# A change to a kernel

A Trainium2 kernel in raw Bass. Each change is traced through the code before it is run; then its result is given, and at the end why.

## The inputs

From the reference program:

~~~python
D_MODEL = 1024
BATCH = 1
SEQ = 256
DEPTH = 1
DEC_BATCH = 8
DEC_SEQ = 4
PAST_LEN = 2048
PAGE_SIZE = 128
MIX_WIDTH = D_MODEL
GDN_HEADS = 4
GDN_DK = 128
GDN_DV = MIX_WIDTH // 2 // GDN_HEADS
GLA_HEADS = 4
GLA_DK = 64
GLA_DV = (MIX_WIDTH - GDN_HEADS * GDN_DV) // GLA_HEADS
GLA_GATE_RANK = 16
GLA_GATE_NORMALIZER = 16.0
CONV_WIDTH = 4
CHUNK = 64
N_EXPERTS = 32
TOP_K = 4
D_FF = D_MODEL
SWIGLU_LIMIT = 7.0
SWIGLU_ALPHA = 1.702
MOE_BLOCK = 128
RMS_EPS = 1e-6
L2_EPS = 1e-6
GDN_QK_W = GDN_HEADS * GDN_DK
GDN_V_W = GDN_HEADS * GDN_DV
GDN_CONV_CH = 2 * GDN_QK_W + GDN_V_W
GLA_QK_W = GLA_HEADS * GLA_DK
GLA_V_W = GLA_HEADS * GLA_DV
IN_SPLITS = (GDN_CONV_CH, GDN_V_W, GDN_HEADS, GDN_HEADS, GLA_QK_W, GLA_QK_W, GLA_V_W, GLA_V_W, GLA_GATE_RANK)
IN_DIM = sum(IN_SPLITS)
kernel_name = "hymba_gdn_gla_moe_step"
_drawn_inputs = setup_inputs
def setup_inputs(seed: int = 0) -> dict:
    key = jax.random.key(seed)
    ks = jax.random.split(key, 24)
    f32 = jnp.float32
    L, D = DEPTH, D_MODEL
    def nrm(k, shape, scale):
        return jax.random.normal(k, shape, f32) * scale
    dt = jnp.exp(jax.random.uniform(ks[9], (L, GDN_HEADS), f32, np.log(1e-3), np.log(1e-1)))
    return {
        "x_prompt": nrm(ks[0], (BATCH, SEQ, D), 1.0),
        "x_sample": nrm(ks[1], (DEC_BATCH, DEC_SEQ, D), 1.0),
        "state_gdn_conv": nrm(ks[2], (L, DEC_BATCH, CONV_WIDTH - 1, GDN_CONV_CH), 1.0),
        "state_gdn": nrm(ks[3], (L, DEC_BATCH, GDN_HEADS, GDN_DK, GDN_DV), 0.1),
        "state_gla": nrm(ks[4], (L, DEC_BATCH, GLA_HEADS, GLA_DK, GLA_DV), 0.1),
        "rms_mix_w": 1.0 + nrm(ks[5], (L, D), 0.02),
        "w_in": nrm(ks[6], (L, D, IN_DIM), D ** -0.5),
        "conv_w": nrm(ks[7], (L, CONV_WIDTH, GDN_CONV_CH), CONV_WIDTH ** -0.5),
        "gdn_a_log": jnp.log(jax.random.uniform(ks[8], (L, GDN_HEADS), f32, 1.0, 16.0)),
        "gdn_dt_bias": dt + jnp.log(-jnp.expm1(-dt)),
        "gdn_norm_w": 1.0 + nrm(ks[10], (L, GDN_DV), 0.02),
        "gla_gk_w": nrm(ks[11], (L, GLA_GATE_RANK, GLA_QK_W), GLA_GATE_RANK ** -0.5),
        "gla_gk_b": nrm(ks[12], (L, GLA_QK_W), 0.01),
        "gla_norm_w": 1.0 + nrm(ks[13], (L, GLA_DV), 0.02),
        "w_out": nrm(ks[14], (L, MIX_WIDTH, D), MIX_WIDTH ** -0.5),
        "rms_ffn_w": 1.0 + nrm(ks[15], (L, D), 0.02),
        "w_router": nrm(ks[16], (L, D, N_EXPERTS), D ** -0.5),
        "b_router": nrm(ks[17], (L, N_EXPERTS), 0.01),
        "w_up": nrm(ks[18], (L, N_EXPERTS, D, 2 * D_FF), D ** -0.5),
        "b_up": nrm(ks[19], (L, N_EXPERTS, 2 * D_FF), 0.01),
        "w_down": nrm(ks[20], (L, N_EXPERTS, D_FF, D), D_FF ** -0.5),
        "b_down": nrm(ks[21], (L, N_EXPERTS, D), 0.01),
        "rms_final_w": 1.0 + nrm(ks[22], (D,), 0.02),
    }
def setup_inputs(seed=0):
    import zlib
    import numpy as np
    out = dict(_drawn_inputs(seed))
    spreads = {}
    factors = {'gla_gk_b': 8.0,
     'b_up': 8.0,
     'b_down': 8.0,
     'rms_final_w': 22.633,
     'gdn_norm_w': 2.668,
     'b_router': 2.724,
     'gla_norm_w': 2.707}
    for name, (base, spread) in spreads.items():
        noise = np.random.default_rng([zlib.crc32(name.encode()), seed]).standard_normal(out[name].shape)
        drawn = base * np.exp(spread * noise) if base else spread * noise
        out[name] = __import__('jax').numpy.asarray(drawn.astype(out[name].dtype))
    for name, factor in factors.items():
        out[name] = (out[name] * factor).astype(out[name].dtype)
    return out
~~~

## The kernel

This version passes the check below. Parts that the changes do not touch are left out, as marked.

~~~python
from contextlib import ExitStack
import concourse.bass as bass
from concourse import mybir
P = 128
F32 = mybir.dt.float32
I32 = mybir.dt.int32
ALU = mybir.AluOpType
ACT = mybir.ActivationFunctionType
AX_X = mybir.AxisListType.X
D = 1024
KT = D // P
SEQ, NB, NS = 256, 8, 4
SMP = NB * NS
T = SEQ + SMP
NTT = 3
TN = [P, P, SMP]
TO = [0, P, 2 * P]
H = 4
QK = 512
CH = 3 * QK
# ... lines 21 to 31 left out
def program(nc, a, o):
    ctx = ExitStack()
    with ctx:
        def sb(name, shape, dt=F32):
            return ctx.enter_context(nc.sbuf_tensor(name, shape, dt))
        def sem(name):
            return ctx.enter_context(nc.semaphore(name))
        bank = [ctx.enter_context(nc.psum_tensor(f"bank{i}", [P, 512], F32)) for i in range(8)]
        def cut(base, at, *shape):
            n = 1
            for s in shape:
                n *= s
            v = base[:, at:at + n]
            if len(shape) == 2:
                v = v.rearrange("p (a b) -> p a b", a=shape[0])
            if len(shape) == 3:
                v = v.rearrange("p (a b c) -> p a b c", a=shape[0], b=shape[1])
            return v
# ... lines 50 to 52 left out
        sgs = cut(ring, 0, NB, H, P)
        S3 = 3 * UNIT
        KQ = cut(ring, S3, 2, H, T)
# ... lines 56 to 71 left out
        kbs = [ring[:, at:at + QK] for at in (S3 + 3456, S3 + 4608, S3 + 5120)]
        crow = ring[:, S3 + 8064:S3 + 8064 + CH]
        gdiag = cut(ring, S3 + 6912, H, T)
# ... lines 75 to 83 stand in the diff
        kdg = cut(xb, 0, 3, 256)
        vg = cut(xb, 1152, 3, 512)
        ob = sb("ob", [P, 3 * D])
# ... lines 87 to 89 left out
        ot = cut(ob, 0, 3, D)
        hist = ob[0:27, 0:D]
        xeT = cut(xb, 0, KT, P)
        yr = xb[:, D:2 * D]
        gu = cut(xb, 2 * D, 2, 512)
# ... lines 95 to 106 left out
        AG = cut(convf, 0, 2 * H, P)
        AGs = cut(convf, 2 * H * P, H, SMP)
        wbc = convf[:, 0:D]
        qf = sb("qkv", [P, 3 * CH])
        qkv = cut(qf, 0, 3, CH)
        x2 = cut(qf, 0, 3, D)
        kgm = cut(qf, 3 * D, NB, P)
        vn = qkv[:, :, 0:QK]
# ... lines 115 to 122 left out
        seqm = sb("seqm", [SMP, NB])
        resets = sb("resets", [P, T])
        sgp = sb("sgp", [P, H, P])
        sls = sb("sls", [P, 2, NB, P])
        slp = sb("slp", [P, 2, P])
        bTf = sb("bT", [P, 2 * T])
        bT = cut(bTf, 0, 2, T)
        S = bTf[:, 0:T]
        lg = mlf[:, 0:96]
        m8 = sb("m8", [P, 3, 8])
        gts = mlf[:, 96:192]
        eqs = mlf[:, 192:288]
        pre = mlf[:, 288:384]
        selm = mlf[:, 384:480]
        gates = mlf[:, 480:576]
        posm = mlf[:, 576:672]
        r32 = mlf[:, 672:768]
# ... lines 140 to 147 left out
        pp = sb("pp", [P, 3, 2])
        gp2 = sb("gp2", [P, 3, 2])
        wsmf = sb("wsm", [P, KT * 80])
# ... lines 151 to 156 stand in the diff
        hist_rest = sb("hist_rest", [P, QK])
        gt = sb("gt", [P, 3, 68])
        eg = sb("eg", [P, 3, H])
        ekd = sb("ekd", [P, 3, H])
# ... lines 161 to 170 stand in the diff
        ss8 = sb("ss8", [P, 24])
        rs8 = sb("rs8", [P, 24])
        mhalf = sb("mhalf", [P, 24])
        ebl = sb("ebl", [P, 2, 10])
        names = """ld_x ld_vec ld_gate ld_cst ld_sm ld_bias ld_st ld_router w_in1 w_in2
            ident_ok masks_ok v_step ss_ok rst_in rst_ok h_ok p_vec vec_ok p_hT
            hT_ok p_cT cT_ok p_at p_proj proj_ok conv_lin conv_sig conv_ok
            cs_ok p_convt convt_ok p_gk gk_x gk_e gk_l bT_ok gate_x gate_e
            gate_l gb_ok p_gt gt_ok gt_exp p_gi di_ok dexp_ok d_ok ss8_ok
            rs8_ok qkn_ok p_qkT qkT_ok p_MA MA_ok p_y y_ok p_inv inv_ok
            p_tm p_ch ch_ok vd_ok p_smp g_abs g_exp g_lvl p_glvl p_low ag_ok
            ebl_ok zg_ok smk_ok smr_ok p_gkd kdg_ok p_gch gch_ok p_gs gsT_ok p_o0 p_gag og_ok slp_ok qs_e qs_ok sq_ok qksq_ok
            osq_ok o_ok p_oT oT_ok w_out w_out2 x_again p_x2 x2_ok xw_ok p_xnT
            xnT_ok p_lgT lgT_ok p_lg route_ok ss2_ok rs2_in xn_ok p_pos kdm_ok dec_ok p_up_s
# ... lines 185 to 204 left out
        sems = {n: sem(n) for n in names}
# ... lines 206 to 209 left out
            def tick(self, ins, name):
                ins.then_inc(sems[name], 1)
                self.n[name] = self.n.get(name, 0) + 1
            def done(self, ins, name):
                self.tick(ins, name)
                self.eng.wait_ge(sems[name], self.n[name])
# ... lines 216 to 224 left out
        def samples(ap):
            return ap.rearrange("p (b j) -> p b j", b=NB)
        @block.sync
        def _(sp):
# ... lines 229 to 234 left out
            for src, at, n in rows:
                sp.dma_start(vrow[at:at + n, :], src).then_inc(sems["ld_vec"], 16)
# ... lines 237 to 241 left out
            for u in range(7):
                if u >= 2:
                    sp.wait_ge(sems["p_proj"], 1 + 4 * (u - 1))
                dst = slot[1 + u % 2].rearrange("p (k n) -> p k n", k=KT)
                sp.dma_start(dst, w_in[:, :, units[u]:units[u] + 512]).then_inc(sems[f"w_in{1 + u % 2}"], 16)
                if u == 1:
# ... lines 248 to 251 left out
                    for h in range(H):
                        sp.dma_start(sgs[:, :, h, :], a["state_gdn"][0, :, h].rearrange("b k v -> k b v")).then_inc(sems["ld_st"], 16)
                    for h in range(H):
                        r = 64 * (h % 2)
                        sp.dma_start(sls[r:r + 64, h // 2, :, :], a["state_gla"][0, :, h].rearrange("b k v -> k b v")).then_inc(sems["ld_st"], 16)
            w_o = a["w_out"].rearrange("l (k p) n -> p (l k) n", p=P)
            for u in range(2):
                sp.wait_ge(sems["p_proj"], (25, 29)[u])
                dst = slot[2 - u].rearrange("p (k n) -> p k n", k=KT)
                sp.dma_start(dst, w_o[:, :, 512 * u:512 * (u + 1)]).then_inc(sems[("w_out", "w_out2")[u]], 16)
            sp.wait_ge(sems["p_gs"], 2)
# ... lines 263 to 281 left out
            sp.wait_ge(sems["p_proj"], 33)
            load_unit(0, 2)
            sp.wait_ge(sems["p_proj"], 37)
# ... lines 285 to 308 left out
            for t in range(NTT):
                sp.wait_ge(sems["y_fin"], t + 1)
                dst = o[0][0, P * t:P * (t + 1), :] if t < 2 else o[1].rearrange("b s d -> (b s) d")
                sp.dma_start(dst, x2[0:TN[t], t, :]).then_inc(sems["st_out"], 16)
            sp.wait_ge(sems["st_out"], 48)
        @block.gpsimd
        def _(g):
# ... lines 316 to 322 left out
            c.done(g.affine_select(out=upi[:], in_=ones[:], compare_op=ALU.is_ge, fill=0.0, base=0,
                                   pattern=[[1, P]], channel_multiplier=-1), "masks_ok")
            us = upis[:].rearrange("p (b s) -> p b s", b=NB)
            c.done(g.affine_select(out=us, in_=upi[0:SMP, 0:SMP].rearrange("p (b s) -> p b s", b=NB),
                                   compare_op=ALU.is_ge, fill=0.0, base=0, pattern=[[-NS, NB], [0, NS]],
                                   channel_multiplier=1), "masks_ok")
            c.done(g.affine_select(out=seqm[:], in_=ones[0:SMP, 0:NB], compare_op=ALU.is_ge, fill=0.0, base=0,
                                   pattern=[[-NS, NB]], channel_multiplier=1), "masks_ok")
            c.done(g.affine_select(out=seqm[:], in_=seqm[:], compare_op=ALU.is_ge, fill=0.0, base=NS - 1,
                                   pattern=[[NS, NB]], channel_multiplier=-1), "masks_ok")
            g.memset(mu[:], 0)
            c.done(g.memset(ml, 0), "masks_ok")
            for l in range(LEVELS):
                w, nb = 1 << l, P >> (l + 1)
                for m, lo, hi in ((mu, w, 2 * w), (ml, 0, w)):
                    v = m[:, l, :].rearrange("p (b r) -> p b r", b=nb)[:, :, lo:hi]
                    c.done(g.memset(v, 1), "masks_ok")
                    other = 0 if m is mu else w
                    c.done(g.affine_select(out=v, in_=v, compare_op=ALU.is_ge, fill=0.0, base=-other,
                                           pattern=[[-2 * w, nb], [0, w]], channel_multiplier=1), "masks_ok")
# ... lines 343 to 348 stand in the diff
                g.tensor_copy(d[:, :, 0:3], raw[:, :, SEQ:SEQ + 3])
                for n in range(4):
# ... lines 351 to 358 stand in the diff
                g.dma_start(dst[:, D:CH], hist_rest[at]).then_inc(sems["hist_out"], 16)
            c.done(g.tensor_tensor(tri[:], upi[:], ident[:], ALU.subtract), "tri_ok")
            c.done(g.tensor_tensor(twos[:].rearrange("p a b -> p (a b)"), ident[:, 0:2 * E_N], ident[:, 2 * E_N:P], ALU.add), "tri_ok")
            c.done(g.iota(slots_io[:], pattern=[[1, CAP]], base=0, channel_multiplier=0,
                          allow_small_or_imprecise_dtypes=True), "tri_ok")
            def seq_rows(h):
                if h < 4:
                    dst, src = kdm, qkv[0:SMP, 2, QK + h * P:QK + (h + 1) * P]
                else:
                    dst, src = kgm, kdg[0:SMP, 2, (h - 4) * P:(h - 3) * P]
                c.tick(g.tensor_tensor(dst[0:SMP], bc(src.unsqueeze(1), SMP, NB, P), bc(seqm[:].unsqueeze(2), SMP, NB, P), ALU.mult), "kdm_ok")
            g.wait_ge(sems["p_smp"], 1)
            for h in range(4):
                c.tick(g.tensor_tensor(sgs[:, :, h, :], sgs[:, :, h, :], bc(egl[:, h, 2:10].unsqueeze(2), P, NB, P), ALU.mult), "dec_ok")
            seq_rows(0)
            g.wait_ge(sems["p_gs"], 1)
            g.wait_ge(sems["ebl_ok"], 2)
            for h in range(4, 6):
                st = sls[:, h - 4]
                c.tick(g.tensor_tensor(st, st, bc(ebl[:, h - 4, 2:10].unsqueeze(2), P, NB, P), ALU.mult), "dec_ok")
# ... lines 379 to 389 left out
            g.dma_start(o[3][0, 0].rearrange("h k v -> k h v"), sgp[:]).then_inc(sems["out_done"], 16)
# ... lines 391 to 394 left out
            for at, n in ((SMP, 32), (64, 64)):
                g.memset(G[at:at + n, 2, :], 0.0)
                g.memset(ot[at:at + n, 2, :], 0.0).then_inc(sems["pad_ok"], 1)
# ... lines 398 to 403 left out
            for h in range(H):
                r = 64 * (h % 2)
                g.dma_start(o[7][0, :, h].rearrange("b k v -> k b v"), sls[r:r + 64, h // 2, :, :]).then_inc(sems["st_out2"], 16)
# ... lines 407 to 413 left out
        def _(pe):
            c = Count(pe)
            def turn(out, src, n):
# ... lines 417 to 423 stand in the diff
            keep_busy(6, 14)
            pe.wait_ge(sems["h_ok"], 3)
            for k in range(KT):
                wait(pe, "hT_ok", k - 3)
                for t in range(NTT):
                    i = turn(bank[k % 4][:, TO[t]:TO[t] + TN[t]], xt[0:TN[t], t, k * P:(k + 1) * P], TN[t])
                c.tick(i, "p_hT")
            def g_sums(t):
# ... lines 432 to 434 left out
                if t == 2:
                    pe.matmul(b[:, P:P + 8], ones[0:4, :], gdiag[0:4, :, P - 1:SEQ:P], start=True, stop=True)
                    i = pe.matmul(b[:, P + 8:P + 40], ones[0:4, :], gdiag[0:4, :, SEQ + NS - 1:T:NS], start=True, stop=True)
                c.tick(i, "p_gi")
            def rows_t(t):
                n = TN[t]
                pe.wait_ge(sems["qkn_ok"], 3 * t + 2)
                for j in range(3):
                    at = 3 * t + j
                    wait(pe, "qkT_ok", at - 3)
                    src = qkv[0:n, t, (QK, 0)[j]:(QK, 0)[j] + QK] if j < 2 else kbs[t][0:n, :]
                    for h in range(H):
                        i = turn(bank[4 + at % 4][:, h * n:(h + 1) * n], src[:, h * P:(h + 1) * P], n)
# ... lines 448 to 481 left out
            pe.wait_ge(sems["v_step"], 1)
# ... lines 483 to 487 left out
            for n in range(12):
                i = turn(bank[4][:, 24 * n:24 * n + 24], crow[0:24, n * P:(n + 1) * P], 24)
# ... lines 490 to 495 left out
            for t in range(NTT):
                i = turn(bank[7][0:TN[t], 68 * t:68 * t + 68], gb[:, TO[t]:TO[t] + TN[t]], 68)
# ... lines 498 to 507 left out
            pe.wait_ge(sems["qkT_ok"], 9)
            for t in range(NTT):
# ... lines 510 to 513 left out
                for j in range(2):
                    b = bank[(4, 5, 6, 7, 0, 1)[2 * t + j]]
                    for h in range(H):
# ... lines 517 to 543 stand in the diff
                    pe.wait_ge(sems[f"w_in{1 + u % 2}"], 16 * (u // 2 + 1))
                    pe.wait_ge(sems["proj_ok"], at)
                w = slot[1 + u % 2].rearrange("p (k n) -> p k n", k=KT)
                for k in range(4 * (x % 2), 4 * (x % 2) + 4):
                    i = pe.matmul(bank[0][:, 0:T], w[:, k, n * P:(n + 1) * P], hT[:, k, :],
                                  start=k == 0, stop=k == KT - 1)
# ... lines 550 to 556 stand in the diff
                gq, gk = (gqk[:, 0:2, :], gqk[:, 2:4, :]) if k == 0 else (gQ, gK)
                wait(pe, "g_lvl", k)
                wait(pe, "ag_ok", k)
# ... lines 560 to 566 left out
                if k < 3:
                    for r in range(2):
                        rows_ = slice(64 * r, 64 * r + 64)
                        for j in range(2):
                            i = pe.matmul(bank[1][0:SMP, (2 * j + r) * SMP:(2 * j + r + 1) * SMP], gk[rows_, j, SEQ:T],
                                          gq[rows_, j, SEQ:T], start=True, stop=True)
                        if r == 0:
                            c.done(i, "p_low")
                c.tick(i, "p_glvl")
            pe.wait_ge(sems["cs_ok"], 3)
            for at in range(6):
                wait(pe, "rows_ok", at - 1)
                for n in range(4):
                    if at < 3:
                        i = turn(bank[2 + at % 2][0:TN[at], n * P:(n + 1) * P], convT[:, n, TO[at]:TO[at] + TN[at]], P)
                    else:
                        i = turn(bank[2 + at % 2][0:27, n * P:(n + 1) * P], cs[:, 4 * (at - 3) + n, :], P)
# ... lines 584 to 613 left out
            vr = lambda t, h: qkv[0:TN[t], t, 2 * QK + h * P:2 * QK + (h + 1) * P]
            kr = lambda t, h: qkv[0:TN[t], t, QK + h * P:QK + (h + 1) * P]
            nr = lambda t, h: vn[0:TN[t], t, h * P:(h + 1) * P]
# ... lines 617 to 634 left out
            for t in range(NTT):
                for j in range(2):
                    at = (0, 256, 0)[t] + j * P
# ... lines 638 to 644 stand in the diff
            heads(bank[6], lambda h: AGt[0][:, h, :], lambda h: vgr(0, h), "p_gag")
            pe.wait_ge(sems["ch_ok"], 2)
            heads(bank[2], lambda h: KQ[:, 0, h, P:SEQ], lambda h: sgp[:, h, :], None)
            heads(bank[3], lambda h: KQ[:, 1, h, P:SEQ], lambda h: sgp[:, h, :], "p_ch")
            pe.wait_ge(sems["kdg_ok"], 3)
            gla_state(0)
# ... lines 651 to 661 stand in the diff
            pe.wait_ge(sems["slp_ok"], 1)
            for h in range(H):
                r = 64 * (h % 2)
                i = pe.matmul(bank[2 + h % 2][:, (h // 2) * P:(h // 2) * P + P], gQ[r:r + 64, h // 2, P:SEQ],
                              slp[r:r + 64, h // 2, :], start=True, stop=True)
# ... lines 667 to 675 stand in the diff
            pe.wait_ge(sems["ch_ok"], 5)
            for t in range(NTT):
                n = TN[t]
                keep_busy(1, (5, 13, 7)[t])
                pe.wait_ge(sems["o_ok"], t + 1)
                for j in range(2):
                    at = 2 * t + j
                    wait(pe, "oT_ok", at - 1)
                    for h in range(H):
                        i = turn(bank[3 + 2 * (at % 2)][:, h * n:(h + 1) * n], ot[0:n, t, (4 * j + h) * P:(4 * j + h + 1) * P], n)
                    c.tick(i, "p_oT")
            def state_update(h):
                pe.wait_ge(sems["kdm_ok"], h + 1)
                b0 = (4, 6, 4, 6, 2, 0)[h]
                if h < 4:
                    wait(pe, "st_ok", h - 1)
                for b in range(NB):
                    out_b = bank[b0 + b // 4]
                    cols = slice((b % 4) * P, (b % 4) * P + P)
                    if h < 4:
                        i = pe.matmul(out_b[:, cols], kdm[0:SMP, b, :], vn[0:SMP, 2, h * P:(h + 1) * P], start=True, stop=True)
# ... lines 697 to 746 left out
            pe.wait_ge(sems["route_ok"], 1)
# ... lines 748 to 764 left out
            def up(i, q):
                pe.wait_ge(sems["sel_ok"], i * 2 + (q + 1))
                for g in range(2):
                    rows_ = slice(64 * g, 64 * g + 64)
                    pe.matmul(bank[2 * q + g][:], sels[q][rows_].rearrange("p h c -> p (h c)"), b_gu[rows_], start=True, stop=False,
                              skip_group_check=True)
# ... lines 771 to 847 left out
        def _(v):
# ... lines 849 to 866 left out
            v.wait_ge(sems["p_vec"], 1)
# ... lines 868 to 873 left out
            c.done(v.tensor_scalar(gtmp[0:4, 0, :], sm[0:4, :], gate2[:, 1:2], None, ALU.add), "v_step")
# ... lines 875 to 882 left out
                    c.done(v.tensor_copy(samples(raw[:, n, HEAD + SEQ:RAW])[:, :, 0:HEAD], samples(old[:, n, :])), "v_step")
# ... lines 884 to 887 left out
                            c.done(v.tensor_scalar(ce[:, n, 0:CW], raw[:, n, 0:CW], w, None, ALU.mult), "v_step")
# ... lines 889 to 897 left out
                c.done(v.tensor_tensor(convT[:, :, 0:SEQ], ce[:, :, 0:SEQ], e[:, :, 0:SEQ], ALU.mult), "v_step")
# ... lines 899 to 903 left out
            def rows(u):
                for t in range(NTT):
                    at = 3 * u + t
                    v.wait_ge(sems["p_convt"], at + 1)
                    dst = qkv[0:TN[t], t, QK * u:QK * (u + 1)]
# ... lines 909 to 915 left out
            c.done(v.tensor_scalar(g0, g0, 0.0, None, ALU.max), "v_step")
            c.done(v.tensor_tensor(g0, g0, gtmp[0:4, 1, :], ALU.add), "v_step")
            c.done(v.tensor_scalar(g0, g0, gate2[:, 2:3], -1.0, ALU.mult, ALU.mult), "v_step")
            c.done(v.tensor_tensor_scan(gb[0:4, :], resets[0:4, :], g0, 0.0, ALU.mult, ALU.add), "v_step")
            be = gtmp[32:36, 0, :]
            c.done(v.tensor_scalar(be, be, 1.0, None, ALU.add), "v_step")
# ... lines 922 to 942 left out
                c.done(v.tensor_scalar(gE[:, j, :], bank[5 + j][:, 0:T], vecT[:, 56 + j:57 + j], None, ALU.add), "v_step")
# ... lines 944 to 946 left out
            c.done(v.tensor_scalar(r8[:, :, 0:4], r8[:, :, 0:4], float(P) ** -0.5, None, ALU.mult), "v_step")
            def hd(ap):
                return ap.rearrange("p (a d) -> p a d", d=P)
# ... lines 950 to 971 left out
            c.done(v.tensor_tensor(nbeg[:], gt[:, :, 32:36], eg[:], ALU.mult), "v_step")
            c.done(v.tensor_scalar(nbeg[:], nbeg[:], -1.0, None, ALU.mult), "v_step")
            v.wait_ge(sems["dexp_ok"], 4)
            v.wait_ge(sems["masks_ok"], 48)
# ... lines 976 to 992 left out
                c.done(v.tensor_copy(Tt[t], eye), "v_step")
# ... lines 994 to 998 left out
            c.done(v.tensor_scalar(gE, gE, 0.0, None, ALU.min), "v_step")
            c.done(v.tensor_tensor(gE, gE, gQ, ALU.subtract), "v_step")
            c.done(v.tensor_scalar(gE, gE, 1.0 / 16, None, ALU.mult), "v_step")
# ... lines 1002 to 1017 left out
                c.done(v.tensor_tensor(e4, b4, bc(b4[:, :, :, w - 1:w], P, 2, nb, 2 * w), ALU.subtract), "v_step")
                c.done(v.scalar_tensor_tensor(out=e, in0=e, scalar=-1.0, in1=e, op0=ALU.mult, op1=ALU.min), "g_abs")
            def decayed(l):
# ... lines 1021 to 1024 left out
                c.done(v.tensor_tensor(gK[:, :, 0:n], gqk[:, 2:4, 0:n], e, ALU.mult), "g_lvl")
            def gather(k):
                v.wait_ge(sems["p_glvl"], k + 1)
                m = mone[:] if k == 0 else mu[:, k - 1, :]
                for r in range(2):
                    dst = AG[:].rearrange("p (q r) i -> p q r i", r=2)[:, :, r, :]
                    i = v.copy_predicated(dst, bc(m.unsqueeze(1), P, 4, P), bank[6 + r][:].rearrange("p (q i) -> p q i", q=4))
# ... lines 1032 to 1035 left out
            for k, (l, t) in enumerate(INV):
# ... lines 1037 to 1049 left out
                if 3 <= k < LEVELS + 3:
                    decayed(k - 3)
                if 2 <= k < LEVELS + 2:
# ... lines 1053 to 1059 stand in the diff
                    for j in range(2):
                        bp = bT[:, j, 0:SEQ].rearrange("p (c i) -> p c i", c=2)
                        bs = bT[:, j, SEQ:T].rearrange("p (b i) -> p b i", b=NB)
                        v.tensor_tensor(gE[:, j, 0:SEQ].rearrange("p (c i) -> p c i", c=2), bc(bp[:, :, P - 1:P], P, 2, P), bp, ALU.subtract)
                        i = v.tensor_tensor(gE[:, j, SEQ:T].rearrange("p (b i) -> p b i", b=NB), bc(bs[:, :, NS - 1:NS], P, NB, NS), bs, ALU.subtract)
                    c.done(i, "g_abs")
            v.wait_ge(sems["ebl_ok"], 3)
# ... lines 1067 to 1072 stand in the diff
            c.done(v.tensor_copy(sgp[:].rearrange("p h d -> p (h d)"), bank[1][:]), "ch_ok")
            v.wait_ge(sems["p_ch"], 3)
            tmp = hd(vn[:, 1, :])
            c.done(v.tensor_tensor(tmp, hd(bank[2][:]), col(nbeg[:, 1, :], P), ALU.mult), "v_step")
            vv = qkv[:, 1, 2 * QK:3 * QK]
            c.done(v.tensor_tensor(vv, vv, vn[:, 1, :], ALU.add), "ch_ok")
            o1 = ot[:, 1, 0:QK]
            c.done(v.tensor_tensor(hd(o1), hd(bank[3][:]), col(eg[:, 1, :], P), ALU.mult), "v_step")
            v.wait_ge(sems["p_ch"], 4)
            c.done(v.tensor_copy(vn[:, 1, :], bank[0][:]), "ch_ok")
            def squares(t):
# ... lines 1084 to 1086 left out
                c.done(v.tensor_scalar(s8, s8, 1.0 / P, EPS, ALU.mult, ALU.add), "osq_ok")
            def unit_rows(t):
                n = TN[t]
                c.done(v.tensor_tensor(hd(ot[0:n, t, :]), hd(ot[0:n, t, :]), bc(r8[0:n, t, :].unsqueeze(2), n, 8, P), ALU.mult), "o_ok")
            def gated(t):
                n = TN[t]
                for j in range(2):
                    v.wait_ge(sems["p_oT"], 2 * t + j + 1)
# ... lines 1095 to 1110 stand in the diff
            c.done(v.tensor_tensor(o1, o1, bank[5][:], ALU.add), "ch_ok")
            v.wait_ge(sems["p_gch"], 2)
            v.wait_ge(sems["og_ok"], 3)
            for r in range(2):
                d = ot[:, 1, QK:D].rearrange("p (j r d) -> p j r d", j=2, r=2)[:, :, r, :]
                i = v.tensor_tensor(d, d, bank[2 + r][:, 0:256].rearrange("p (j d) -> p j d", j=2), ALU.add)
            c.done(i, "gch_ok")
            v.wait_ge(sems["rs8_ok"], 2)
# ... lines 1119 to 1127 stand in the diff
            squares(2)
            v.wait_ge(sems["rs8_ok"], 3)
            unit_rows(1)
# ... lines 1131 to 1133 left out
            for j in range(2):
                i = v.scalar_tensor_tensor(out=slp[:, j, :], in0=slp[:, j, :], scalar=ebl[:, j, 1:2], in1=bank[4][:, j * P:(j + 1) * P],
                                           op0=ALU.mult, op1=ALU.add)
# ... lines 1137 to 1139 left out
            def states(h):
                v.wait_ge(sems["p_up_s"], h + 1)
                v.wait_ge(sems["dec_ok"], h + 1)
                for k in range(2):
                    st = sgs[:, 4 * k:4 * k + 4, h, :] if h < 4 else sls[:, h - 4, 4 * k:4 * k + 4, :]
                    i = v.tensor_tensor(st, st, bank[(4, 6, 4, 6, 2, 0)[h] + k][:].rearrange("p (b d) -> p b d", b=4), ALU.add)
# ... lines 1146 to 1149 left out
            for j in range(2):
                for t in range(NTT):
# ... lines 1152 to 1157 left out
                    c.tick(v.tensor_tensor(by_rows(ot[0:TN[t], t, cols]), by_cols(d), by_cols(wbc[0:TN[t], cols]), ALU.mult), "xw_ok")
            v.wait_ge(sems["ss2_ok"], 3)
            c.done(v.tensor_scalar(rst[:], ss[:], 1.0 / D, EPS, ALU.mult, ALU.add), "rs2_in")
# ... lines 1161 to 1163 left out
            for t in range(NTT):
                n = TN[t]
                c.tick(v.tensor_scalar(ot[0:n, t, :], ot[0:n, t, :], rst[0:n, t:t + 1], None, ALU.mult), "xn_ok")
            v.memset(lg[:], 0.0)
            v.memset(r32[:], 1.0)
            c.done(v.memset(selm[:], 0.0), "v_step")
            c.done(v.memset(r32[:, 0:3 * E_N:E_N], 0.0), "v_step")
            v.wait_ge(sems["p_lg"], 1)
            for t in range(NTT):
                n = TN[t]
                c.done(v.scalar_tensor_tensor(out=lg[0:n, E_N * t:E_N * (t + 1)], in0=bank[4][0:n, E_N * t:E_N * (t + 1)],
                                              scalar=rst[0:n, t:t + 1], in1=brt[0:n], op0=ALU.mult, op1=ALU.add), "lg_ok")
# ... lines 1176 to 1179 left out
            m1, m4 = m8[:, :, 0:1], m8[:, :, 3:4]
            c.done(v.tensor_tensor(e3(gates), e3(lg), c3(m1), ALU.subtract), "lg_ok")
            c.done(v.tensor_tensor(e3(gts), e3(lg), c3(m4), ALU.is_gt), "v_step")
# ... lines 1183 to 1192 stand in the diff
            c.done(v.reciprocal(den[:], den[:]), "v_step")
            c.done(v.tensor_tensor(e3(gates), e3(gates), c3(den[:].unsqueeze(2)), ALU.mult), "gat_ok")
            c.done(v.memset(posm[:], 0.0), "v_step")
            v.wait_ge(sems["p_pos"], 1)
            for t in range(NTT):
                n = TN[t]
                cols = slice(E_N * t, E_N * (t + 1))
                c.done(v.scalar_tensor_tensor(out=posm[0:n, cols], in0=bank[5][0:n, cols], scalar=1.0, in1=selm[0:n, cols], op0=ALU.add, op1=ALU.mult), "v_step")
            c.done(v.tensor_scalar(posm[:], posm[:], -1.0, None, ALU.add), "v_step")
            def pick_gu(q, e):
                v.tensor_copy(sels[q], bc(twos[:, :, bass.ds(e, 1)], P, 2, CAP)).then_inc(sems["sel_ok"], 1)
            def swiglu(i, q):
# ... lines 1205 to 1210 left out
                v.scalar_tensor_tensor(out=gu[:, 1], in0=gu[:, 1], scalar=1.0, in1=gu[:, 0], op0=ALU.add, op1=ALU.mult).then_inc(sems["ta_ok"], 1)
# ... lines 1212 to 1215 left out
            def gain(w, ats=range(6), banks=(6, 7, 6, 7, 6, 7)):
                for at in ats:
# ... lines 1218 to 1220 left out
                    v.tensor_tensor(d, d, bank[banks[at]][0:TN[t], :], ALU.add).then_inc(sems["sc_ok"], 1)
# ... lines 1222 to 1246 left out
            c.done(v.tensor_reduce(cnt[0:1, 0:1], bank[6][0:1, 0:E_N], AX_X, ALU.max), "v_step")
            for k in range(4):
                c.done(v.tensor_scalar(cgt[0:1, k:k + 1], cnt[0:1, 0:1], float(CAP * (k + 1)), None, ALU.is_gt), "v_step")
            c.done(v.tensor_reduce(cnt[0:1, 1:2], cgt[0:1, :], AX_X, ALU.add), "v_step")
            c.done(v.tensor_scalar(cnt[0:1, 1:2], cnt[0:1, 1:2], 1.0, None, ALU.add), "v_step")
# ... lines 1252 to 1284 left out
        def _(act):
            c = Count(act)
            act.wait_ge(sems["ld_x"], 32)
            act.wait_ge(sems["v_step"], 2)
# ... lines 1289 to 1291 left out
            def land(at):
                act.wait_ge(sems["p_proj"], at + 1)
# ... lines 1294 to 1301 left out
            for u in range(3):
                raw, ce = raws[u % 2], ces[u % 2]
                wait(act, "conv_ok", u - 1)
                wait(act, "cs_ok", u - 1)
# ... lines 1306 to 1317 left out
                act.wait_ge(sems["conv_lin"], u + 1)
                act.wait_ge(sems["cs_ok"], u + 1)
# ... lines 1320 to 1330 left out
            def turned(t):
                n = TN[t]
                for j in range(3):
                    at = 3 * t + j
                    act.wait_ge(sems["p_qkT"], at + 1)
                    dst = (KQ[:, 0], KQ[:, 1], kbT)[j][:, :, TO[t]:TO[t] + n]
# ... lines 1337 to 1339 left out
            act.wait_ge(sems["cs_ok"], 3)
            for n in range(4):
# ... lines 1342 to 1348 left out
                c.tick(act.copy(convT[:, n, :], b[:, 0:T]), "proj_ok")
                if n == 1:
                    for t in range(NTT):
                        act.wait_ge(sems["di_ok"], t + 1)
                        c.tick(act.activation(Dtt[t], Dtt[t], ACT.Exp), "dexp_ok")
                    act.wait_ge(sems["di_ok"], 4)
                    c.tick(act.activation(egl[:], egl[:], ACT.Exp), "dexp_ok")
            act.wait_ge(sems["conv_ok"], 3)
            for at in range(6):
                act.wait_ge(sems["p_rows"], at + 1)
                dst = vg[0:TN[at], at, :] if at < 3 else (hist[:, 0:512], hist[:, 512:D], hist_rest[0:27, :])[at - 3]
                n = TN[at] if at < 3 else 27
                c.tick(act.copy(dst, bank[2 + at % 2][0:n, :]), "rows_ok")
            for k, (l, t) in enumerate(INV):
                n = TN[t]
                act.wait_ge(sems["p_y"], k + 1)
                c.tick(act.copy(Yt[t], bank[INV_BANKS[t][0]][0:n, 0:H * n].rearrange("p (h i) -> p h i", h=H)), "y_ok")
                for x in gate_tiles[k]:
                    act.wait_ge(sems["p_proj"], 22 + x)
                    wait(act, "zg_ok", x - 3)
                    b = bank[0]
                    act.copy(zg[:, x, :], b[:, 0:T])
                    c.tick(act.activation(ce_z[:, x % 4, :], b[:, 0:T], ACT.Sigmoid), "proj_ok")
                if 3 <= k < 3 + LEVELS:
                    n = T if k - 3 < 2 else SEQ
# ... lines 1374 to 1386 stand in the diff
                    act.copy(ebl[:, :, 0:2], bT[:, :, P - 1:SEQ:P])
                    c.done(act.copy(ebl[:, :, 2:10], bT[:, :, SEQ + NS - 1:T:NS]), "gt_exp")
                    c.done(act.activation(ebl[:], ebl[:], ACT.Exp), "ebl_ok")
                if k == 5 + LEVELS:
                    act.wait_ge(sems["g_abs"], LEVELS + 2)
                    c.tick(act.activation(gE, gE, ACT.Exp), "ebl_ok")
            act.wait_ge(sems["p_gkd"], 1)
            for t in range(NTT):
                n = TN[t]
                at = (0, 256, 0)[t]
                c.tick(act.copy(kdg[0:n, t, :], bank[(4, 4, 7)[t]][0:n, at:at + 256]), "kdg_ok")
            act.wait_ge(sems["hist_out"], 64)
            act.wait_ge(sems["p_o0"], 1)
            c.tick(act.copy(ot[:, 0, 0:QK], bank[5][:]), "og_ok")
            act.wait_ge(sems["p_gag"], 1)
            c.tick(act.copy(ot[:, 0, QK:D], bank[6][:]), "og_ok")
            act.wait_ge(sems["p_gch"], 1)
            c.tick(act.copy(slp[:].rearrange("p j d -> p (j d)"), bank[4][:, 0:256]), "slp_ok")
            act.wait_ge(sems["p_gag"], 2)
            c.tick(act.copy(ot[:, 1, QK:D], bank[7][:]), "og_ok")
            act.wait_ge(sems["og_ok"], 3)
            for t in range(NTT):
# ... lines 1409 to 1411 left out
                if t == 2:
                    act.wait_ge(sems["smr_ok"], 3)
# ... lines 1414 to 1434 left out
            def rows_in(j, b, value):
                act.wait_ge(sems["p_gat"], value)
                act.copy(xeT[:, 4 * j:4 * j + 4, :].rearrange("p a b -> p (a b)"), bank[b][:]).then_inc(sems["xe_ok"], 1)
# ... lines 1438 to 1440 left out
            def turned_act(w):
                act.wait_ge(sems["p_at"], w)
                act.copy(aT.rearrange("p a b -> p (a b)"), bank[4][:]).then_inc(sems["aT_ok"], 1)
            def rows_out(q, w):
                act.wait_ge(sems["p_yd"], w)
                for h in range(2):
                    act.copy(yr[CAP * q:CAP * (q + 1), 512 * h:512 * (h + 1)], bank[5][CAP * h:CAP * (h + 1), :]).then_inc(sems["yb_ok"], 1)
# ... lines 1448 to 1451 left out
            act.copy(S[0:E_N], bank[5][0:E_N, 0:T]).then_inc(sems["S_ok"], 1)
            act.wait_ge(sems["rnd_ok"], 1)
            rounds = act.value_load(rnd[0:1, 0:1], min_val=1, max_val=5)
            with act.Fori(0, rounds * PAIRS) as i:
# ... lines 1456 to 1458 left out
                act.copy(S, bank[6][:, 0:T]).then_inc(sems["S_ok"], 1)
# ... lines 1460 to 1491 left out
~~~

## The check

Each version is built for the chip and then run in the instruction-level simulator with its race detector on. The run must end, and the outputs must be finite and agree with the reference within bounds. A version can fail by a data race, a semaphore race, a deadlock, NaN or inf, wrong values, a read of memory that it has not written, or a refusal by the build. The simulator fills memory that was never written with NaN and refuses most reads of bytes that still belong to an earlier tile.

## Change 1, to the kernel above

~~~diff
--- before.py
+++ after.py
@@ -75,9 +75,6 @@
         kdm = cut(ring, S3 + 9216, NB, P)
         qksq = ring[:, S3 + 8 * RAW:S3 + 8 * RAW + D]
         osqs = [ring[:, at:at + D] for at in (S3 + 8064, S3 + 6912)]
-        skT = sb("skT", [P, 2, P])
-        sqT = sb("sqT", [P, 2, 64])
-        qs = sb("qs", [P, 2, SMP])
         xb = sb("xb", [P, 3 * D])
         xt = cut(xb, 0, 3, D)
         gqk = cut(xb, 0, 4, T)
@@ -151,6 +148,11 @@
         wsm = cut(wsmf, 0, KT, 80)
         wr = cut(wsmf, 0, KT, E_N)
         brt = wsmf[:, KT * E_N:KT * E_N + E_N]
+        MS = 2 * SMP + NS
+        kqmf = sb("kqm", [P, 3 * NB * MS])
+        kqm = [kqmf[:, NB * MS * h:NB * MS * (h + 1)] for h in range(3)] + [wsmf[:, 0:NB * MS]]
+        MG = SMP + NS
+        qsmf = sb("qsm", [P, NB * MG])
         sm = sb("sm", [80, T])
         gb = sb("gb", [68, T])
         gtmp = sb("gtmp", [36, 2, T])
@@ -161,10 +163,13 @@
         nbeg = sb("nbeg", [P, 3, H])
         egl = sb("egl", [P, H, 10])
         gate2 = sb("gate2", [4, 3])
-        vrow = sb("vrow", [60, P])
+        vrowf = sb("vrow", [P, P])
+        vrow = vrowf[0:60]
+        qs = cut(vrowf, 0, 2, SMP)
         vecT = sb("vecT", [P, 60])
         gkw = sb("gkw", [80, 256])
         cT = sb("cT", [P, 12, 24])
+        qsm = [qsmf[:, 0:NB * MG], cT[:].rearrange("p a b -> p (a b)")]
         cs = sb("cs", [P, 12, 27])
         ss = sb("ss", [P, 3])
         rst = sb("rst", [P, 3])
@@ -343,6 +348,10 @@
                     c.done(g.affine_select(out=v, in_=v, compare_op=ALU.is_ge, fill=0.0, base=other + w - 1,
                                            pattern=[[2 * w, nb], [0, w]], channel_multiplier=-1), "masks_ok")
             c.done(g.tensor_copy(mone[:], ident[:]), "masks_ok")
+            g.memset(kqmf[:], 0.0)
+            g.memset(qsm[0], 0.0).then_inc(sems["masks_ok"], 1)
+            g.wait_ge(sems["p_proj"], 1)
+            g.memset(kqm[3], 0.0).then_inc(sems["masks_ok"], 1)
             for u in range(3):
                 g.wait_ge(sems["proj_ok"], 1 + 4 * (u + 1))
                 d, raw = cs[:, 4 * u:4 * u + 4, :], raws[u % 2]
@@ -351,8 +360,15 @@
                     r = samples(raw[:, n, HEAD + SEQ:RAW])
                     i = g.tensor_copy(samples(d[:, n, 3:27]), r[:, :, NS:NS + HEAD])
                 c.done(i, "cs_ok")
+            g.wait_ge(sems["conv_lin"], 3)
+            g.memset(qsm[1], 0.0).then_inc(sems["masks_ok"], 1)
             g.wait_ge(sems["ss8_ok"], 1)
             c.done(g.tensor_tensor(rs8[:], ss8[:], mhalf[:], ALU.pow), "rs8_ok")
+            g.wait_ge(sems["qkT_ok"], 9)
+            g.wait_ge(sems["masks_ok"], 50)
+            for h in range(H):
+                own = kqm[h].rearrange("p (b r) -> p b r", r=MS)[:, :, 0:2 * SMP].rearrange("p b (a q) -> p b a q", a=2)[:, :, :, 0:NS]
+                g.tensor_copy(own, KQ[:, :, h, SEQ:T].rearrange("p a (b j) -> p b a j", b=NB)).then_inc(sems["cs_ok"], 1)
             g.wait_ge(sems["rows_ok"], 6)
             for dst, at in ((o[2][0, 0], slice(0, 3)), (o[5].rearrange("l b r c -> (l b r) c"), slice(3, 27))):
                 g.dma_start(dst[:, 0:D], hist[at]).then_inc(sems["hist_out"], 16)
@@ -417,7 +433,7 @@
                 return pe.transpose(out, src, ident[0:n, 0:n])
             pe.wait_ge(sems["ident_ok"], 2)
             pe.wait_ge(sems["ld_vec"], 80)
-            c.tick(turn(bank[7][:, 0:60], vrow[:], 60), "p_vec")
+            c.tick(turn(bank[7][:, 0:60], vrow, 60), "p_vec")
             def keep_busy(b, times):
                 for _ in range(times):
                     pe.matmul(bank[b][:, 0:P], ident[:], ident[:], start=True, stop=True)
@@ -517,27 +533,25 @@
                         i = pe.matmul(b[0:n, h * n:(h + 1) * n], KQ[:, 0, h, tok],
                                       (kbT[:, h, tok], KQ[:, 1, h, tok])[j], start=True, stop=True)
                     c.tick(i, "p_MA")
-            def gdn_sample(b, h0):
-                if b == 0 and h0 == 0:
+            def gdn_sample(h, b0):
+                if b0 == 0 and h == 0:
                     pe.wait_ge(sems["ld_st"], 128)
                     pe.wait_ge(sems["ag_ok"], 3)
-                for h in range(h0, h0 + 2):
-                    ov = bank[1][:, 64 * h:64 * h + 64].rearrange("p (a i) -> p a i", a=2)[:, :, NS * b:NS * (b + 1)]
-                    i = pe.matmul(ov, sgs[:, b, h, :], KQ[:, :, h, SEQ + NS * b:SEQ + NS * (b + 1)], start=True, stop=True)
-                if b == NB - 1 and h0 == 2:
+                    pe.wait_ge(sems["cs_ok"], 7)
+                for b in range(b0, b0 + 2):
+                    i = pe.matmul(bank[1][0:2 * SMP, h * P:(h + 1) * P], kqm[h][:, 2 * SMP * b:2 * SMP * (b + 1)], sgs[:, b, h, :],
+                                  start=b == 0, stop=b == NB - 1)
+                if b0 == NB - 2 and h == H - 1:
                     c.tick(i, "p_smp")
-            def gla_sample(r, b):
-                if b == 0 and r == 0:
+            def gla_sample(j, b):
+                if b == 0 and j == 0:
                     pe.wait_ge(sems["qs_ok"], 1)
-                    pe.wait_ge(sems["smk_ok"], 1)
-                if b == 0 and r == 1:
-                    pe.wait_ge(sems["p_low"], 4)
-                for j in range(2):
-                    at = 64 * r + 32 * j + NS * b
-                    i = pe.matmul(bank[1][:, at:at + NS], sls[64 * r:64 * r + 64, j, b, :],
-                                  qs[64 * r:64 * r + 64, j, NS * b:NS * (b + 1)], start=True, stop=True)
-                if b == NB - 1:
-                    c.tick(i, "p_low" if r == 0 else "p_gs")
+                    pe.wait_ge(sems["smk_ok"], 2)
+                for r in range(2):
+                    i = pe.matmul(bank[1][SMP * r:SMP * (r + 1), j * P:(j + 1) * P], qsm[j][64 * r:64 * r + 64, SMP * b:SMP * (b + 1)],
+                                  sls[64 * r:64 * r + 64, j, b, :], start=b == 0, stop=b == NB - 1, skip_group_check=True)
+                if b == NB - 1 and j == 1:
+                    c.tick(i, "p_gs")
             def gate_half(x):
                 u, n, at = 5 + x // 8, x // 2 % 4, 21 + x // 2
                 if x % 2 == 0:
@@ -550,7 +564,7 @@
                     if k == KT - 1:
                         c.tick(i, "p_proj")
                     if 6 <= x < 10:
-                        gdn_sample(2 * (x - 6) + k % 4 // 2, 2 * (k % 2))
+                        gdn_sample(x - 6, 2 * (k % 4))
                     if 10 <= x < 14:
                         gla_sample((x - 10) // 2, 4 * (x % 2) + k % 4)
             def gla_level(k):
@@ -638,7 +652,7 @@
                     i = turn(bank[(4, 4, 7)[t]][0:TN[t], at:at + P], gK[:, j, TO[t]:TO[t] + TN[t]], P)
             c.tick(i, "p_gkd")
             pe.wait_ge(sems["ch_ok"], 1)
-            pe.wait_ge(sems["gsT_ok"], 1)
+            pe.wait_ge(sems["gsT_ok"], 2)
             heads(bank[1], lambda h: kr(0, h), lambda h: nr(0, h), "p_ch")
             heads(bank[5], lambda h: Att[0][:, h, :], lambda h: nr(0, h), "p_o0")
             pe.wait_ge(sems["rows_ok"], 6)
@@ -651,11 +665,6 @@
             heads(bank[7], lambda h: AGt[1][:, h, :], lambda h: vgr(1, h), "p_gag")
             pe.wait_ge(sems["ch_ok"], 3)
             heads(bank[0], lambda h: Ut[1][:, h, :], lambda h: vr(1, h), "p_ch")
-            for j in range(2):
-                pe.wait_ge(sems["og_ok"], 2 + j)
-                for h in range(H):
-                    i = turn(bank[6 + j][0:SMP, h * P:(h + 1) * P], skT[:].rearrange("p a b -> p (a b)")[:, 64 * h + 32 * j:64 * h + 32 * j + 32], P)
-            c.tick(i, "p_smp")
             pe.wait_ge(sems["ch_ok"], 4)
             heads(bank[1], lambda h: kr(1, h), lambda h: nr(1, h), "p_ch")
             heads(bank[5], lambda h: Att[1][:, h, :], lambda h: nr(1, h), "p_ch")
@@ -667,9 +676,8 @@
             c.tick(i, "p_gch")
             gla_state(1)
             pe.wait_ge(sems["smr_ok"], 1)
+            pe.wait_ge(sems["og_ok"], 2)
             heads(bank[6], lambda h: Ut[2][:, h, :], lambda h: vr(2, h), "p_smp", SMP)
-            for h in range(H):
-                i = turn(bank[7][0:SMP, h * P:(h + 1) * P], sqT[:, h % 2, 32 * (h // 2):32 * (h // 2) + 32], P)
             heads(bank[0], lambda h: AGt[2][:, h, :], lambda h: vgr(2, h), "p_gs", SMP)
             pe.wait_ge(sems["smr_ok"], 2)
             heads(bank[6], lambda h: Att[2][:, h, :], lambda h: nr(2, h), "p_smp", SMP)
@@ -1053,7 +1061,11 @@
                     level(k - 2)
                 if k == 5:
                     v.wait_ge(sems["qs_e"], 1)
-                    c.tick(v.tensor_tensor(qs[:], qs[:], gqk[:, 0:2, SEQ:T], ALU.mult), "qs_ok")
+                    v.wait_ge(sems["masks_ok"], 51)
+                    for j in range(2):
+                        own = qsm[j].rearrange("p (b r) -> p b r", r=MG)[:, :, 0:NS]
+                        i = v.tensor_tensor(own, samples(qs[:, j, :]), samples(gqk[:, j, SEQ:T]), ALU.mult)
+                    c.tick(i, "qs_ok")
                 if k == 4 + LEVELS:
                     v.wait_ge(sems["ebl_ok"], 2)
                     c.done(v.tensor_tensor(gQ, gqk[:, 0:2, :], gE, ALU.mult), "g_abs")
@@ -1067,6 +1079,12 @@
             c.done(v.tensor_tensor(gK, gqk[:, 2:4, :], gE, ALU.mult), "g_lvl")
             def col(ap, n):
                 return bc(ap.unsqueeze(2), n, H, P)
+            os_ = ot[0:SMP, 2, 0:QK]
+            vs = qkv[0:SMP, 2, 2 * QK:3 * QK]
+            v.wait_ge(sems["smk_ok"], 2)
+            c.done(v.tensor_tensor(hd(vn[0:SMP, 2, :]), hd(vn[0:SMP, 2, :]), col(nbeg[0:SMP, 2, :], SMP), ALU.mult), "v_step")
+            c.done(v.tensor_tensor(hd(os_), sgp[0:SMP], col(eg[0:SMP, 2, :], SMP), ALU.mult), "v_step")
+            c.done(v.tensor_tensor(vs, vs, vn[0:SMP, 2, :], ALU.add), "smr_ok")
             v.wait_ge(sems["p_ch"], 1)
             c.done(v.tensor_copy(vn[:, 0, :], bank[0][:]), "ch_ok")
             v.wait_ge(sems["p_ch"], 2)
@@ -1095,16 +1113,10 @@
                     z = zg[:, 4 * j:4 * j + 4, TO[t]:TO[t] + n]
                     c.done(v.scalar_tensor_tensor(out=z, in0=bank[3 + 2 * j][:, 0:4 * n].rearrange("p (h i) -> p h i", h=H), scalar=vecT[:, 58 + j:59 + j],
                                                   in1=z, op0=ALU.mult, op1=ALU.mult), "oT_ok")
-            v.wait_ge(sems["p_smp"], 2)
-            os_ = ot[0:SMP, 2, 0:QK]
-            vs = qkv[0:SMP, 2, 2 * QK:3 * QK]
-            c.done(v.tensor_tensor(hd(vn[0:SMP, 2, :]), hd(bank[6][0:SMP, :]), col(nbeg[0:SMP, 2, :], SMP), ALU.mult), "v_step")
-            v.tensor_tensor(hd(os_), hd(bank[7][0:SMP, :]), col(eg[0:SMP, 2, :], SMP), ALU.mult)
-            c.done(v.tensor_tensor(vs, vs, vn[0:SMP, 2, :], ALU.add), "smr_ok")
             v.wait_ge(sems["p_ch"], 5)
             c.done(v.tensor_tensor(sgp[:], sgp[:], bc(egl[:, :, 1:2], P, H, P), ALU.mult), "v_step")
             c.done(v.tensor_tensor(sgp[:].rearrange("p h d -> p (h d)"), sgp[:].rearrange("p h d -> p (h d)"), bank[1][:], ALU.add), "ch_ok")
-            v.wait_ge(sems["p_smp"], 3)
+            v.wait_ge(sems["p_smp"], 2)
             c.done(v.tensor_copy(vn[0:SMP, 2, :], bank[6][0:SMP, :]), "smr_ok")
             squares(0)
             v.wait_ge(sems["p_ch"], 6)
@@ -1119,9 +1131,9 @@
             unit_rows(0)
             v.wait_ge(sems["p_gs"], 2)
             og = ot[0:SMP, 2, QK:D]
-            c.done(v.tensor_copy(og, bank[7][0:SMP, :]), "v_step")
+            v.wait_ge(sems["gsT_ok"], 2)
             c.done(v.tensor_tensor(og, og, bank[0][0:SMP, :], ALU.add), "v_step")
-            v.wait_ge(sems["p_smp"], 4)
+            v.wait_ge(sems["p_smp"], 3)
             c.done(v.tensor_tensor(os_, os_, bank[6][0:SMP, :], ALU.add), "smr_ok")
             squares(1)
             gated(0)
@@ -1183,10 +1195,10 @@
             c.done(v.tensor_tensor(e3(eqs), e3(lg), c3(m4), ALU.is_equal), "v_step")
             c.done(v.tensor_reduce(ndd[:], e3(gts), AX_X, ALU.add), "v_step")
             c.done(v.tensor_scalar(ndd[:], ndd[:], -1.0, float(TOPK), ALU.mult, ALU.add), "v_step")
-            c.done(v.tensor_tensor_scan(pre[:], r32[:], eqs[:], 0.0, ALU.mult, ALU.add), "v_step")
+            c.done(v.tensor_tensor_scan(pre[:], r32[:], eqs, 0.0, ALU.mult, ALU.add), "v_step")
             c.done(v.tensor_tensor(e3(pre), e3(pre), c3(ndd[:].unsqueeze(2)), ALU.is_le), "v_step")
-            c.done(v.tensor_tensor(eqs[:], eqs[:], pre[:], ALU.mult), "v_step")
-            c.done(v.tensor_tensor(selm[:], gts[:], eqs[:], ALU.add), "route_ok")
+            c.done(v.tensor_tensor(eqs, eqs, pre[:], ALU.mult), "v_step")
+            c.done(v.tensor_tensor(selm[:], gts[:], eqs, ALU.add), "route_ok")
             v.wait_ge(sems["gexp_ok"], 1)
             c.done(v.tensor_tensor(gates[:], gates[:], selm[:], ALU.mult), "v_step")
             c.done(v.tensor_reduce(den[:], e3(gates), AX_X, ALU.add), "v_step")
@@ -1374,13 +1386,16 @@
                     act.wait_ge(sems["g_abs"], k - 2)
                     c.tick(act.activation(gE[:, :, 0:n], gE[:, :, 0:n], ACT.Exp), "g_exp")
                 if k == 4:
-                    c.tick(act.activation(qs[:], bT[:, :, SEQ:T], ACT.Exp), "qs_e")
+                    c.tick(act.activation(qs, bT[:, :, SEQ:T], ACT.Exp), "qs_e")
                 if k == 9:
                     act.wait_ge(sems["p_smp"], 1)
-                    c.tick(act.copy(skT[:].rearrange("p a b -> p (a b)"), bank[1][:, 0:256]), "smk_ok")
+                    c.tick(act.copy(vn[0:SMP, 2, :], bank[1][0:SMP, :]), "smk_ok")
+                    c.tick(act.copy(sgp[0:SMP].rearrange("p h d -> p (h d)"), bank[1][SMP:2 * SMP, :]), "smk_ok")
                 if k == 11:
                     act.wait_ge(sems["p_gs"], 1)
-                    c.tick(act.copy(sqT[:].rearrange("p a b -> p (a b)"), bank[1][:, 0:128]), "gsT_ok")
+                    for r in range(2):
+                        dst = ot[0:SMP, 2, QK:D].rearrange("p (j r d) -> p j r d", j=2, r=2)[:, :, r, :]
+                        c.tick(act.copy(dst, bank[1][SMP * r:SMP * (r + 1), 0:2 * P].rearrange("p (j d) -> p j d", j=2)), "gsT_ok")
                 if k == 3 + LEVELS:
                     act.wait_ge(sems["g_lvl"], LEVELS)
                     c.tick(act.activation(gE, bT, ACT.Exp), "ebl_ok")
~~~

### Trace

1. Hunks in order.
 - `skT`, `sqT` and `qs` lose their buffers.
 - `kqm` (three parts in new `kqmf`, the fourth in `wsmf`) and `qsmf` are added.
 - `vrow` and `qs` share `vrowf`; `qsm[1]` lies over `cT`.
 - GpSimd gains zero memsets (`masks_ok` 49 to 51) and copies from `KQ` (`cs_ok` 4 to 7).
 - `gdn_sample` and `gla_sample` accumulate token rows in bank 1.
 - PE loses two transpose groups; its `gsT_ok` wait becomes 2 and an `og_ok` 2 wait is added.
 - DVE builds `qsm` and moves the sample `vn`/`os_`/`vs` block earlier; `p_smp` waits drop by one.
 - `eqs[:]` becomes `eqs`.
 - ACT evacuates bank 1 to `vn`, `sgp` and `ot`.

2. Does the shifted window pick one sequence only? MS = 68. Entries of sequence b sit at 68b + 32a + q, q in 0..3; PE reads 64b to 64b+63. Relative position of its own entries: 4b + 32a + q. For b=0 that is 0..3 and 32..35, for b=3 12..15 and 44..47, for b=7 28..31 and 60..63. Sequence b+1 begins at relative 4b+68, beyond the window. Sequence b-1 ends at 4b-33, which is -5 at b=7. The last window ends at 512, inside 544. For `qsm`, MG = 36: own entries at 4b + q, next at 4b+36, previous ending at 4b-33. Both are exactly block diagonal. NB*MG = 288 equals 12*24 of `cT`, and 544 fits in `wsmf`'s 640.

3. Who zeroes these bytes first? The printed `masks_ok` count is upi 1, us 1, seqm 2, memset 1, 7 levels of 6, mone 1: 48, matching DVE's wait. Then `qsm[0]` gives 49, `kqm[3]` 50, `qsm[1]` 51. `kqmf`'s memset has no increment of its own; each Q7 core takes its instructions in turn and the Trainium skill, on the GPSIMD engine, says an instruction completes only when all eight cores are done, so count 49 covers it. GpSimd waits for 50 before copying over the zeros. DVE waits for 51 before writing `qsm`. Covered on both paths.

4. Do the aliases hold live data? `kqm[3]` is cleared after `p_proj` 1, the small projection: GpSimd's `1 + 4 * (u + 1)` shows one projection ahead of the units. `cT` is cleared after `conv_lin` 3, when the history has entered `raw`. `vrow` is read by `p_vec`, long before ACT writes `qs` at k==4. The router load into `wsmf` is in left-out lines, so its order against PE's reads of `kqm[3]` is not visible.

5. Can GpSimd's new waits close a cycle? It waits for `conv_lin` 3 after issuing its third `cs_ok`, which ACT needs. `qkT_ok` 9 needs `rs8_ok` 1, issued just before. The history DMAs now start later, but ACT asks for `hist_out` only after its INV loop. PE asks for `cs_ok` 7 at x=6, while `qkT_ok` 9 is already a wait earlier on PE. No cycle.

6. GDN accumulation. x=6..9 give h=0..3; k%4=0..3 gives b0=0,2,4,6. Start falls at b=0, stop at b=7, tick at h=3, b0=6. Output is 64 partitions by 128 columns; `start` for h=1 clears bits over bank 1's two quadrants, but h=0 is complete by then. Could a `gla_level` with k<3 clear them midway? The kept `ag_ok` 3 wait at the first call means those levels are already consumed. Interleaved gate matmuls are in bank 0.

7. GLA accumulation. x=10,11 give j=0 with b=0..3 and 4..7; x=12,13 give j=1. r=0 writes partitions 0..31, r=1 writes 32..63, so the two open groups lie in different quadrants and neither `start` clears the other's bits. They are different row tiles, and the old `p_low` wait between them is gone. Is that a bank conflict? On PSUM the Trainium skill quotes the vendor forbidding different row tiles in the same bank at once, while its measured collisions are per bank × quadrant and different quadrants ran clean for engine pairs. The old code wrote the same quadrants from both row tiles, which explains its wait; the new one does not. This is not fully settled, though the measured rule is on its side. No printed line needs the removed `p_low` increment, since `c.done` keeps its own count.

8. Evacuation. `KQ[:,0]` holds K and `KQ[:,1]` Q (`turned` pairs them with the source offsets `(QK, 0)` of `rows_t`). Rows 0..31 are K·S into `vn`, rows 32..63 Q·S into `sgp[0:32]`; DVE multiplies them by `nbeg` and `eg`, as the old banks 6 and 7 did. `smk_ok` 2 gates both DVE and the reuse of bank 1 by `gla_sample`. `vn` overwrites the q rows of t=2; PE's transposes of those precede `p_smp` 1. DVE later overwrites `sgp` after its own read, with `c.done` between. ACT's GLA copy places j, r at head 2j+r, the old `sqT[:, h % 2, 32*(h//2)]` order. `gsT_ok` 2 gates bank 1's next PE write and DVE's add.

9. Counts after removal. `p_smp`: sample 1, Ut 2, Att 3, matching DVE's 2 and 3. `smr_ok`: early block 1, vn copy 2, os_ 3, matching PE and ACT. `p_gs` stays 1 then 2. The removed transposes carried `og_ok` 2 and 3: bank 6 regains 2 ahead of Ut. Bank 7's next visible PE use is `state_update`, after `o_ok`, which follows DVE's `og_ok` 3 wait. All sums agree.

10. Early writes to `ot` t=2. `hist` covers `ob` columns 0..1023 only; t=2 is 2048..3071. Other views of `ob` are in left-out lines. Space grows by (1632+288-448)*4 = 5888 bytes per partition; the total cannot be formed. The `eqs` edit only drops a slice.

11. Weighing: algebra, counts and waits all close. The riskiest new access is the pair of row tiles in bank 1, closed by `bank[1][SMP * r:SMP * (r + 1), ...]` giving each its own quadrant. Next come the unseen router load and `ob` views. The forecast is a pass, with a PSUM conflict as the main alternative.

Verdict before the run: it passes the check (chance of passing: 72 in 100).

### Result

The version failed with a data race.

~~~text
PsumBankConflict: PSUM bank conflict (core 0): PE WRITE(bank5) and the earlier Activation READ(bank5) both use PSUM bank 5, partitions 0-31, and nothing orders them: the earlier instruction is Activation instruction #140 and engine PE is only synchronized with Activation instructions through #139.
Prior Instruction I-3262 : ACT TensorCopy wait:S[p_o0]>=1 out=[dt.float32@ob_set:[[3072, 128], [1, 512]]] in=[dt.float32@bank5_set:[[512, 128], [1, 512]]]  update:S[og_ok]++1
Current Instruction I-1382 :  PE Matmult out=[dt.float32@bank5_set:[[512, 128], [1, 128]]] in=[dt.float32@qkv_set+1536:[[4608, 128], [1, 128]], dt.float32@ring_set+17408:[[24576, 128], [1, 128]]] start_tensor_calc=True stop_tensor_calc=True tile_size=(128, 128) tile_position=(0, 0) 
~~~

## Trying a fix

The PE matmul writes bank 5 from `qkv_set+1536`, row 0 of `nr(1, 0)`, so it is `heads(bank[5], lambda h: Att[1][:, h, :], ...)`. The earlier reader is ACT's copy of `bank[5]` into `ot[:, 0, 0:QK]`, which waits for `p_o0` and ticks `og_ok` to 1. PE's wait for `ch_ok` 4 orders DVE, which had not waited for this copy. Before the change, the transposes ahead of that line waited for `og_ok` 2 and 3, which also covered this copy. The change deleted them and put `og_ok` 2 back only before `Ut[2]`, after the bank 5 write. Step 9 accounted for banks 6 and 7 but missed bank 5. One repair is to give PE `og_ok` of at least 1 before the write. Moving the existing wait for 2 up covers bank 5 and still precedes bank 6's reuse; bank 7's printed reuse follows `o_ok`.

~~~diff
--- before.py
+++ after.py
@@ -667,4 +667,5 @@
             heads(bank[0], lambda h: Ut[1][:, h, :], lambda h: vr(1, h), "p_ch")
             pe.wait_ge(sems["ch_ok"], 4)
+            pe.wait_ge(sems["og_ok"], 2)
             heads(bank[1], lambda h: kr(1, h), lambda h: nr(1, h), "p_ch")
             heads(bank[5], lambda h: Att[1][:, h, :], lambda h: nr(1, h), "p_ch")
@@ -677,5 +678,4 @@
             gla_state(1)
             pe.wait_ge(sems["smr_ok"], 1)
-            pe.wait_ge(sems["og_ok"], 2)
             heads(bank[6], lambda h: Ut[2][:, h, :], lambda h: vr(2, h), "p_smp", SMP)
             heads(bank[0], lambda h: AGt[2][:, h, :], lambda h: vgr(2, h), "p_gs", SMP)
~~~

Count 2 follows ACT's reads of banks 5 and 6, and PE now has it before writing either. No cycle arises: both copies need only `hist_out` 64, `p_o0` 1 and `p_gag` 1, and the old program waited for `og_ok` 3 at this place. No count or buffer changes. The remaining risk is a second fault later on, in left-out views of `ob` or the router's load into `wsmf`, or in bank 7's reuse. A pass is likely. Chance of passing: 83 in 100.

The patched version passed the check.

The pass bears out the ordering and gives no sign of a second fault; the version was not run on a chip. The fault is cured with slightly more order than needed: count 1 covers bank 5, while count 2 ahead of `heads(bank[1], ...)` also holds that group and the bank 5 group for ACT's bank 6 copy. The forecast's "need only" is false: ACT's `p_gkd` wait also precedes both copies.

## Why change 1 failed

The rule is the message's conflict check, and the Trainium skill on PSUM agrees: a TensorE write and a ScalarE access to one bank and quadrant at once raise an error and can return wrong data. On a chip the results would be at risk when the two overlap; if PE wins outright, `ot` receives the wrong chunk's product (not run).

The trace in hindsight. Step 9 went wrong. It followed only banks 6 and 7, the banks the removed transposes wrote, as if a wait protected only the instruction next to it. Listing every PE write between the deleted block and the new `og_ok` wait would have reached the `Att[1]` group and its earlier reader on ACT.

Step 5 had half of the evidence: it saw ACT wait for `hist_out`, but tested only for a cycle, not for a PSUM reader held late. Its claim that the history DMAs now start later is not shown: their own `rows_ok` 6 wait needs PE transposes that already come after PE's `qkT_ok` 9 wait.

Step 11's statement that the waits all close was false. It also called the row tiles in bank 1 closed, while step 7 had left them "not fully settled". That layout remains in the patched version, whose pass settles nothing about the chip. The "PSUM conflict" that step 11 named as the alternative concerned this pair, not bank 5. The window arithmetic, `masks_ok` counts and 5888 bytes recount correctly.

To carry over. When a block with semaphore waits is removed or moved later, check every later access on that engine, up to a wait that restores the order, against everything that the removed counts covered, lower counts of the same semaphore included, and not just the banks the block used.
